# A change to a kernel

A Trainium2 kernel in raw Bass. Each change is traced through the code before it is run; then its result is given, and at the end why.

## The inputs

From the reference program:

~~~python
D_MODEL = 1024
BATCH = 1
SEQ = 1024
DEPTH = 2
SSM_WIDTH = D_MODEL // 2
SSM_GROUP = 16
SSM_GROUPS = SSM_WIDTH // SSM_GROUP
SSM_STATE = 64
DT_MIN = 1e-3
DT_MAX = 1e-1
N_HEADS = 8
QK_NOPE = 64
QK_ROPE = 32
QK_DIM = QK_NOPE + QK_ROPE
V_DIM = 64
Q_LORA = 256
KV_LORA = 128
ROPE_BASE = 10000.0
Q_BLOCK = 128
D_FF = -(-8 * D_MODEL // (3 * 256)) * 256
N_MOD = 6
EPS = 1e-6
IN_SIZES = (SSM_WIDTH, Q_LORA, KV_LORA, QK_ROPE, D_MODEL, D_MODEL)
IN_COLS = SSM_WIDTH + Q_LORA + KV_LORA + QK_ROPE + 2 * D_MODEL
kernel_name = "hybrid_s5_mla_adaln_trunk"
~~~

The reference program's inputs, by name, type and shape:

~~~text
x: float32 [1, 1024, 1024]
c: float32 [1, 1024]
positions: int32 [1, 1024]
w_ada: float32 [2, 1024, 6144]
b_ada: float32 [2, 6144]
norm1_g: float32 [2, 1024]
w_in: float32 [2, 1024, 2976]
ssm_a_re: float32 [2, 32, 64]
ssm_a_im: float32 [2, 32, 64]
ssm_log_dt: float32 [2, 32]
ssm_b_re: float32 [2, 32, 64, 16]
ssm_b_im: float32 [2, 32, 64, 16]
ssm_c_re: float32 [2, 32, 16, 64]
ssm_c_im: float32 [2, 32, 16, 64]
ssm_d: float32 [2, 512]
w_glu: float32 [2, 512, 512]
b_glu: float32 [2, 512]
w_a_out: float32 [2, 512, 1024]
q_norm_g: float32 [2, 256]
w_uq: float32 [2, 256, 768]
kv_norm_g: float32 [2, 128]
w_uk: float32 [2, 128, 512]
w_uv: float32 [2, 128, 512]
w_b_out: float32 [2, 512, 1024]
w_out: float32 [2, 1024, 1024]
norm2_g: float32 [2, 1024]
w_gate: float32 [2, 1024, 2816]
w_up: float32 [2, 1024, 2816]
w_down: float32 [2, 2816, 1024]
final_g: float32 [1024]
~~~

## The kernel

This version passes the check below. Parts that the changes do not touch are left out, as marked.

~~~python
from contextlib import ExitStack
import math
import numpy as np
import concourse.bass as bass
from concourse import mybir
from concourse.alu_op_type import AluOpType as ALU
ACT = mybir.ActivationFunctionType
F32 = mybir.dt.float32
F32R = mybir.dt.float32r
BF16 = mybir.dt.bfloat16
I32 = mybir.dt.int32
P = 128
# ... lines 13 to 21 left out
SSM_GROUP, SSM_STATE = 16, 64
DVE_CONSTS = 6
S_MAG, S_MAG8, S_AD, S_AD8, S_DT, S_K, S_T1, S_T2, S_NR, S_DEN, S_CR, S_CI, S_SCI = range(6, 19)
# ... lines 25 to 27 left out
    def __init__(self, sem, per_layer, before=0):
        self.sem, self.per_layer, self.before = sem, per_layer, before
    def at(self, l, n):
        return l * self.per_layer + (n + self.before)
# ... lines 32 to 50 left out
    for first, v in ((ROW_B_ADA, b_ada), (ROW_N1, norm1_g), (ROW_N2, norm2_g), (ROW_BGLU, b_glu), (ROW_QN, q_norm_g),
                     (ROW_KVN, kv_norm_g), (ROW_C, c), (ROW_FG, final_g[None])):
# ... lines 53 to 67 left out
def trunk(nc, x, c, positions, pos_q, row_consts, state_space, rope_const, w_first, w_ada, w_in, w_glu, w_a_out, w_uq, w_uk, w_uv,
# ... lines 69 to 71 left out
    KT = D // P
    TT = SEQ // P
    HALF = SEQ // 2
    SSM = w_glu.shape[1]
    G, N_STATE, M = SSM // SSM_GROUP, SSM_STATE, SSM_GROUP
    CH = 8
    NC = SEQ // CH
    Q_LORA, KV_LORA = w_uq.shape[1], w_uk.shape[1]
    HEADS = w_uk.shape[2] // QK_NOPE
    PAIRS = HEADS // 2
# ... lines 82 to 85 left out
    assert CH * M == P and FT % 2 == 0 and CHUNKS % 2 == 1
    U_U = 0
    U_GATE = 4
    U_CKV, U_CQ, U_KR = 20, 21, 23
# ... lines 90 to 95 stand in the diff
    U_OUT = 42
    U_FFN = 50
    UNITS = U_FFN + 3 * FT
# ... lines 99 to 101 left out
    u_dram = nc.dram_tensor("u_scratch", (P, G, CH, M), F32, kind="Internal").ap()
    y_dram = nc.dram_tensor("y_scratch", (4, P, SEQ), F32, kind="Internal").ap()
# ... lines 104 to 108 left out
    with ctx:
# ... lines 110 to 118 left out
        ident = sb("ident", [P, P])
# ... lines 120 to 136 left out
        tk = sb("tk", [P, SEQ])
# ... lines 138 to 143 left out
        d_t, ldt = (s5p[:, 4 * G * M + n * G:4 * G * M + (n + 1) * G] for n in (2, 3))
# ... lines 145 to 153 left out
        k_hi = sb("k_hi", [P, 2, SEQ], F32R)
        place(128)
        latn_lo = sb("latn_lo", [P, 3, SEQ], F32R)
        k_lo = sb("k_lo", [P, 2, SEQ], F32R)
# ... lines 158 to 162 left out
        uc = sb("uc", [P, G, CH, M])
        place(96)
        lat = sb("lat", [P, 3, SEQ])
        lat_sq = sb("lat_sq", [P, 3, SEQ])
        lat_rb = sb("lat_rb", [P, 2, SEQ])
        place(108)
        kr_t = sb("kr_t", [P, 2, SEQ])
# ... lines 170 to 190 left out
        o_hi = sb("o_hi", [P, PAIRS, SEQ], F32R)
        o_lo = sb("o_lo", [P, PAIRS, SEQ], F32R)
# ... lines 193 to 195 left out
        c_n = sb("c_n", [P, G, M])
        pw_s = sb("pw_s", [P, 2, G, CH + 1])
        sm = sb("sm", [P, 20, G])
# ... lines 199 to 203 left out
        ub = sb("ub", [P, 2, 4, P])
# ... lines 205 to 223 left out
        yt_q = sb("yt_q", [P, SEQ])
# ... lines 225 to 234 left out
        yg_hi = sb("yg_hi", [P, 4, SEQ], F32R)
        place(128)
        yg_lo = sb("yg_lo", [P, 4, SEQ], F32R)
# ... lines 238 to 262 left out
        half = sb("half", [P, SEQ])
# ... lines 264 to 271 left out
        ps = ctx.enter_context(nc.psum_tensor("ps", [P, 8, 512], F32))
        def pair(b, lo=0, hi=P):
            return ps[lo:hi, b:b + 2, :].rearrange("p a b -> p (a b)")
        credits = []
        def count(name, per_layer, before=0, credit=0):
            counter = Count(ctx.enter_context(nc.semaphore(name)), per_layer, before + credit)
            if credit:
                credits.append((counter, credit))
            return counter
# ... lines 281 to 283 left out
        w_lo_done = count("w_lo_done", UNITS, credit=1)
        unit_used = count("unit_used", UNITS, credit=1)
# ... lines 286 to 314 left out
        z_act = count("z_act", 8 + 2 * KT)
        tables_ready = count("tables_ready", 0)
        tables_stored = count("tables_stored", 48)
# ... lines 318 to 324 stand in the diff
        mod_ready = count("mod_ready", 6, 2)
# ... lines 326 to 334 left out
        lat_hi_done = count("lat_hi_done", 3)
# ... lines 336 to 342 stand in the diff
        k_hi_done = count("k_hi_done", 4 * PAIRS)
        q_hi_done = count("q_hi_done", 4 * PAIRS)
        q_ready = count("q_ready", 4 * PAIRS)
# ... lines 346 to 360 left out
        o_ready = count("o_ready", 2 * PAIRS)
        s5_loaded = count("s5_loaded", 16)
        s5_pe = count("s5_pe", 8, -1, credit=2)
# ... lines 364 to 370 stand in the diff
        toe_col_done = count("toe_col_done", 8)
        toe_mm = count("toe_mm", 8, credit=2)
        toe_ready = count("toe_ready", 8, credit=1)
        v12_mm = count("v12_mm", 8)
        rot_step = count("rot_step", 18 * 8, credit=1)
        y_gelu = count("y_gelu", 8, credit=1)
        yt_mm = count("yt_mm", 8)
        yt_ev = count("yt_ev", 8)
# ... lines 379 to 381 left out
        glu_sig = count("glu_sig", 4)
        glu_mul = count("glu_mul", 4, credit=1)
        yg_hi_done = count("yg_hi_done", 4)
        yg_ready = count("yg_ready", 4)
        gl_loaded = count("gl_loaded", 32 * KT)
        mg_free = count("mg_free", KT, credit=2)
# ... lines 388 to 400 left out
        def wait(eng, counter, l, n):
            if counter.at(l, n) > 0:
                eng.wait_ge(counter.sem, counter.at(l, n))
        def apart(eng):
            eng.sem_inc(waited.sem, 1)
# ... lines 406 to 408 left out
        def unit_ready(eng, l, n, q=0):
            eng.wait_ge(w_lo_done.sem, w_lo_done.at(l, n + 1) + 2 * q)
# ... lines 411 to 419 left out
        PLAIN = [(lambda t: t, lambda t: t)]
# ... lines 421 to 430 left out
        def split_hi(act, l, n, q=0, pieces=PLAIN):
            s = n % 2
            act.wait_ge(raw_loaded[s].sem, raw_loaded[s].at(l, 32 * (n // 2 + 1)) + 32 * q)
            if l or n:
                act.wait_ge(unit_used.sem, unit_used.at(l, n - 1) + 2 * q)
            for dst, src in pieces:
                last = act.activation(dst(whi[:, s, :]), src(raw[:, s, :]), ACT.Copy)
            last.then_inc(w_hi_done.sem, 1)
        def split_lo(pool, l, n, q=0, pieces=PLAIN):
            s = n % 2
            pool.wait_ge(w_hi_done.sem, w_hi_done.at(l, n + 1) + 2 * q)
            for dst, src in pieces:
                last = pool.tensor_tensor(dst(wlo[:, s, :]), src(raw[:, s, :]), dst(whi[:, s, :].bitcast(F32)),
                                          ALU.subtract)
            last.then_inc(w_lo_done.sem, 1)
        def load_unit(sp, l, n, parts, q=0):
            s = n % 2
            if l or n:
                sp.wait_ge(w_lo_done.sem, w_lo_done.at(l, n - 1) + 2 * q)
# ... lines 450 to 452 left out
        def products(pe, outs, w_h, w_l, xs, first, last):
            for o, (x_h, _) in zip(outs, xs):
                pe.matmul(o, w_h, x_h, start=first, stop=False)
            for o, (_, x_l) in zip(outs, xs):
                pe.matmul(o, w_h, x_l, start=False, stop=False)
# ... lines 458 to 472 stand in the diff
            if step < 0 or step >= STEPS:
# ... lines 474 to 489 left out
        def tile_products(pe, s, bank, hi, lo, kts, n_cols=P, col=0, first=True, last=True):
            kts = list(kts)
            view_h = whi[:, s, :].rearrange("p (k n) -> p k n", n=n_cols)
            view_l = wlo[:, s, :].rearrange("p (k n) -> p k n", n=n_cols)
            for wk, xk in kts:
                end = products(pe, [ps[:, bank, :], ps[:, bank + 1, :]], view_h[:, wk, col:col + P],
                               view_l[:, wk, col:col + P], halves(hi, lo, xk),
                               first and wk == kts[0][0], last and wk == kts[-1][0])
            return end
# ... lines 499 to 503 left out
        def _(sp):
# ... lines 505 to 528 left out
            for l in range(DEPTH):
# ... lines 530 to 545 left out
                for side, table in enumerate((tq, tk)):
                    sp.dma_start(rope_dram[side], table[:, :]).then_inc(tables_stored.sem, 16)
                sp.wait_ge(c_stored.sem, 16)
                wait(sp, sq_mm, l, 2)
# ... lines 550 to 561 stand in the diff
                        m, k = n // KT + 2, n % KT
                        load_ada(l, m, k, ada_used.at(l, n - 1))
# ... lines 564 to 571 left out
                for t in range(2 * KT + 4):
                    if t < 2 * KT:
                        gate_unit(U_GATE + t, t)
                    else:
# ... lines 576 to 582 stand in the diff
                sp.dma_start(mask[:, :, :], mask_dram).then_inc(tables_loaded.sem, 16)
                wait(sp, yt_stored, l, 64)
                apart(sp)
                for side, table in enumerate((tq, tk)):
# ... lines 587 to 594 left out
                def glu_units():
                    for a in range(2):
# ... lines 597 to 608 stand in the diff
                        wait(sp, o_norm, l, n - 1)
                        apart(sp)
# ... lines 611 to 616 stand in the diff
                    if i:
                        row_scales(i - 1, 1)
# ... lines 619 to 622 left out
                    else:
                        wait(sp, side_mm, l, 10 * PAIRS)
                        apart(sp)
                        wait(sp, q_ready, l, 4 * PAIRS)
                        apart(sp)
# ... lines 628 to 634 stand in the diff
                    load_unit(sp, l, U_MERGE + t, [(dst[:, 0:4, :], w_a_out[l][:, col].rearrange("(k p) n -> p k n", p=P)),
                                                   (dst[:, 4:8, :], w_b_out[l][:, col].rearrange("(k p) n -> p k n", p=P))])
                def out_unit(t):
                    load_unit(sp, l, U_OUT + t, tile_unit(t, w_out[l], slice(t * P, (t + 1) * P)))
# ... lines 639 to 645 left out
                    return [(raw[:, n % 2, k * 4 * P:(k + 1) * 4 * P], src[k]) for k in range(2)]
# ... lines 647 to 652 stand in the diff
                    wait(sp, side, l, 16 * KT)
                    apart(sp)
                for t in range(KT):
                    wait(sp, mg_free, l, t)
# ... lines 657 to 663 left out
                for t in range(KT):
# ... lines 665 to 668 left out
                    if t == 0:
                        wait(sp, unit_used, l, U_OUT)
# ... lines 671 to 675 left out
                def chunk_units(cc, q, tile, after_first=None):
                    n = U_FFN + 4 + 6 * cc
                    for a in range(2):
                        for w_i, w in enumerate((w_gate, w_up)):
                            first = tile + 2 + 2 * cc + a
# ... lines 681 to 684 left out
                    for d in range(2):
                        first = tile + 2 * cc
# ... lines 687 to 708 left out
        def _(pool):
            pool.memset(ident[:, :], 0.0).then_inc(pool_const.sem, 1)
# ... lines 711 to 725 left out
            for t in range(2):
                split_lo(pool, 0, U_U + t)
# ... lines 728 to 734 stand in the diff
                        return v[:, grp, :].unsqueeze(2).broadcast_to([P, 4, CH, M])
# ... lines 736 to 750 left out
                    def outputs():
                        (re, im), (nre, sim) = ((t[:, 0], t[:, 1]) for t in (abar_powers, pw_s))
                        step[0] += 6 if step[0] == 9 * b else 0
# ... lines 754 to 760 stand in the diff
                for b in range(8):
                    inputs, outputs = matrices(b)
# ... lines 763 to 769 stand in the diff
                split_lo(pool, l, U_KR, 0, KR)
                split_lo(pool, l, U_HEAD, 0, HEAD)
                split_lo(pool, l, U_HEAD + 1, 0, HEAD)
                wait(pool, w_lo_done, l, U_HEAD + 2)
# ... lines 774 to 780 stand in the diff
                    wait(pool, q_hi_done, l, n + 1)
                    pool.tensor_tensor(q_lo[:, head, half_cols(t)], q_f[:, half_cols(t)],
                                       q_hi[:, head, half_cols(t)].bitcast(F32), ALU.subtract).then_inc(q_ready.sem, 1)
# ... lines 784 to 788 left out
                def head_lo(i, head):
                    rows, n = slice(64 * head, 64 * head + 64), 2 * i + head
                    wait(pool, o_hi_done, l, n + 1)
                    pool.tensor_tensor(o_lo[rows, i, :], o_un[rows, :], o_hi[rows, i, :].bitcast(F32), ALU.subtract)\
# ... lines 793 to 808 stand in the diff
                        if i + 1 < PAIRS:
                            split_lo(pool, l, U_HEAD + 2 * (i + 1) + u, 0, HEAD)
                        else:
                            split_lo(pool, l, U_GLU + u)
# ... lines 813 to 818 left out
                    if i + 1 < PAIRS:
                        for t in range(2):
                            query_lo(QE, i + 1, t)
                        wait(pool, q_ready, l, 4 * i + 6)
# ... lines 823 to 826 left out
                    if i:
# ... lines 828 to 841 stand in the diff
                    split_lo(pool, l, U_OUT + n + 2)
# ... lines 843 to 866 left out
        def _(pe):
# ... lines 868 to 875 left out
            def mean_squares(l, o):
                occ, half = divmod(o, 2)
# ... lines 878 to 892 left out
            for l in range(DEPTH):
# ... lines 894 to 916 left out
                for k in range(U_FIRST):
                    wait(pe, h_ready, l, h_number(1, k) + 1)
                    last = u_products(k, range(4, CH))
                    if k % 2:
                        last.then_inc(unit_used.sem, 1)
                for k in range(U_FIRST, KT):
                    wait(pe, h_ready, l, h_number(1, k) + 1)
                    last = u_products(k, U_STEPS)
                    if k % 2:
                        last.then_inc(unit_used.sem, 1)
                def batch_transposes(b):
# ... lines 928 to 931 left out
                    if b >= 3 and b % 2:
                        wait(pe, yt_ev, l, b - 1)
                    for side in range(2):
                        for g in range(4):
                            src = (be, m_v2)[side][:, j, g, :, :]
# ... lines 937 to 943 stand in the diff
                    last.then_inc(s5_tr.sem, 1)
                def batch_states(b):
# ... lines 946 to 951 left out
# ... lines 952 to 958 stand in the diff
                    for jj in range(CH):
                        lo = (CH - 1 - jj) * M
                        last = pe.matmul(ps[:, 6, jj * 4 * M:(jj + 1) * 4 * M], shift[:, lo:lo + P],
                                         toe_col[:, :, :].rearrange("p g m -> p (g m)"), start=True, stop=True)
                    last.then_inc(toe_mm.sem, 1)
                def batch_outputs(b):
                    j = b % 2
                    wait(pe, mat_step, l, 9 * b + 9)
                    wait(pe, toe_ready, l, b + 1)
                    wait(pe, rot_step, l, 18 * b + 18)
                    wait(pe, y_gelu, l, b)
# ... lines 970 to 990 left out
                def half_unit(u, b, half):
                    end = tile_products(pe, u % 2, b, h_hi, h_lo, [(k, k) for k in range(4 * half, 4 * half + 4)],
                                        first=(half == 0), last=(half == 1))
                    if half:
                        end[1].then_inc(unit_used.sem, 1)
                for t in range(2 * KT):
                    unit_ready(pe, l, U_GATE + t)
                    wait(pe, z_act, l, 2 * t + 2 if t < 2 else 7 + t)
                    for half in range(2):
                        half_unit(U_GATE + t, 2 * (t % 2), half)
                        if t == 1 and half == 0:
                            wait(pe, z_act, l, 8)
                        s5_part(2 * t + half)
# ... lines 1004 to 1010 stand in the diff
# ... lines 1011 to 1025 left out
                wait(pe, z_act, l, 7 + 2 * KT)
                latent_unit(U_CKV)
                wait(pe, z_act, l, 8 + 2 * KT)
# ... lines 1029 to 1041 stand in the diff
                    unit_ready(pe, l, u)
                    w_h, w_l = whi[:, u % 2, :], wlo[:, u % 2, :]
                    for k in range(2):
                        end = products(pe, [ps[:, bank, :]], w_h[:, k * P:(k + 1) * P], w_l[:, k * P:(k + 1) * P],
                                       [halves(latn_hi, latn_lo, k)[t]], k == 0, k == 1)
                    end[0].then_inc(side_mm.sem, 1)
# ... lines 1048 to 1051 left out
                def values(i, t, bank):
                    s = (U_HEAD + 2 * i + 1) % 2
                    unit_ready(pe, l, U_HEAD + 2 * i + 1)
                    for a in range(4):
                        tok = slice((4 * t + a) * P, (4 * t + a + 1) * P)
                        o = ps[:, bank, a * P:(a + 1) * P]
                        pe.matmul(o, latn_hi[:, 2, tok], whi[:, s, 256:384], start=True, stop=False)
                        pe.matmul(o, latn_hi[:, 2, tok], wlo[:, s, 256:384], start=False, stop=False)
                        last = pe.matmul(o, latn_lo[:, 2, tok], whi[:, s, 256:384], start=False, stop=True)
                    last.then_inc(side_mm.sem, 1)
                def scores(step):
                    i, g = divmod(step, 2 * TT)
                    head = g // TT
                    q = slice((g % TT) * P, (g % TT + 1) * P)
                    b = 2 * (step % 2)
                    if g % TT == 0:
# ... lines 1068 to 1074 stand in the diff
                        kk = half_cols(t)
                        first = pe.matmul(ps[:, b + t, :], q_hi[:, head, q], k_hi[:, head, kk], start=True, stop=False)
                        if g == 6:
                            first.then_inc(unit_used.sem, 1)
                        pe.matmul(ps[:, b + t, :], q_hi[:, head, q], k_lo[:, head, kk], start=False, stop=False)
                        last = pe.matmul(ps[:, b + t, :], q_lo[:, head, q], k_hi[:, head, kk], start=False, stop=True)
                    last.then_inc(s_mm.sem, 1)
# ... lines 1082 to 1088 stand in the diff
                        for k in range(4):
# ... lines 1090 to 1093 left out
                def outputs(n, part):
                    i, m = divmod(n // 2, 4)
                    head = m // 2
                    if n % TT == 0:
                        wait(pe, side_out, l, 10 * i + 7 + part)
# ... lines 1099 to 1112 left out
                for t in range(2):
# ... lines 1114 to 1123 stand in the diff
                    if step < STEPS:
# ... lines 1125 to 1128 left out
                    if side:
                        kind, i, t = side
                        wait(pe, side_out, l, side_number(*side))
# ... lines 1132 to 1140 left out
                for a in range(2):
                    unit_ready(pe, l, U_GLU + a)
                    for kts in (Y_ORDER[:2], Y_ORDER[2:]) if a == 0 else (Y_ORDER,):
                        if a == 0:
                            wait(pe, y_ready, l, 2 if kts[0] == 0 else 4)
                        for nn in range(2):
                            if 2 * a + nn == 3:
                                wait(pe, o_sum, l, 4 * PAIRS)
                            for k in kts:
# ... lines 1150 to 1166 stand in the diff
                    for k in range(KT):
                        if n == 0:
                            wait(pe, mg_ready, l, KT if k == KT - 1 else KT - 1)
                        end = tile_products(pe, n % 2, 2 * (n % 2), mg_hi, mg_lo, [(k, k)],
                                            first=(k == 0), last=(k == KT - 1))
                    end[1].then_inc(unit_used.sem, 1)
# ... lines 1173 to 1180 left out
                last_out(KT - 2, 1, range(KT)).then_inc(unit_used.sem, 1)
# ... lines 1182 to 1184 left out
                last_out(KT - 1, 1, range(4, KT)).then_inc(unit_used.sem, 1)
                def up_products(n, q, c_static, c_reg, tiles=(0, 1)):
                    for a in tiles:
                        for w_i in range(2):
# ... lines 1189 to 1197 left out
                            end = tile_products(pe, u % 2, b, h_hi, h_lo, [(k, k) for k in range(KT)])
# ... lines 1199 to 1270 left out
        def _(act):
            def copy(dst, src):
                return act.activation(dst, src, ACT.Copy)
# ... lines 1274 to 1313 left out
            for l in range(DEPTH):
# ... lines 1315 to 1319 left out
                for o, k in H_ORDER[5:]:
                    hidden_hi(l, o, k)
                    if (o, k) == (0, 5):
# ... lines 1323 to 1333 stand in the diff
                    if n < CH - 1:
                        wait(act, u_mm, l, n + 1)
                    else:
# ... lines 1337 to 1348 stand in the diff
                def batch_column(b):
                    wait(act, toe_col_mm, l, b + 1)
                    copy(toe_col[:, :, :], ps[:, 6, 0:4 * M].rearrange("p (g m) -> p g m", g=4))\
# ... lines 1352 to 1357 stand in the diff
                                   ps[:, 7, :].rearrange("p (g j m) -> p j g m", g=4, m=M),
                                   ACT.Gelu_apprx_tanh).then_inc(y_gelu.sem, 1)
                def channel_rows(q):
                    for s in range(2):
                        wait(act, yt_mm, l, 2 * q + s + 1)
                        if q and s == 0:
# ... lines 1364 to 1370 stand in the diff
                        if part == 0:
# ... lines 1372 to 1378 left out
                for t in range(2 * KT):
# ... lines 1380 to 1382 left out
                    wait(act, unit_used, l, U_GATE + t + 1)
                    if t >= 2:
                        wait(act, gst_spilled[t % 2], l, 16 * (t // 2))
                    act.activation(gst[:, t % 2, :], pair(2 * (t % 2)), ACT.Sigmoid).then_inc(z_act.sem, 1)
                    wait(act, z_act, l, 9 + t)
                    act.dma_start(gate_dram[t], gst[:, t % 2, :]).then_inc(gst_spilled[t % 2].sem, 16)
                    s5_part(2 * t + 1)
# ... lines 1390 to 1397 stand in the diff
                    act.activation(std[:, side, :], ps[:, 2 * side, 0:TT], ACT.Sqrt, bias=eps_col[:, :])\
                        .then_inc(lat_std.sem, 1)
                def latent_scale(side):
                    wait(act, lat_rb_mm, l, side + 1)
                    copy(lat_rb[:, side, :], pair(2 * side)).then_inc(lat_rb_ready.sem, 1)
                def latent_hi(n):
                    wait(act, lat_t, l, n + 1)
                    copy(latn_hi[:, LATENT_ORDER[n], :], lat[:, LATENT_ORDER[n], :]).then_inc(lat_hi_done.sem, 1)
# ... lines 1406 to 1432 left out
                def value_hi(i, t, bank):
                    wait(act, side_mm, l, side_number(VS, i, t) + 1)
                    copy(v_st[:, 4 * t:4 * t + 4, 0::3, :], ps[:, bank, :].rearrange("p (k a n) -> p k a n", k=4, a=2))\
                        .then_inc(v_hi_done.sem, 1)
                def head_part(M):
# ... lines 1438 to 1440 left out
                    if i and m % 2 == 0:
                        wait(act, o_ready, l, 2 * (i - 1) + head + 1)
                    wait(act, pv_mm, l, 2 * (M + 1))
                    copy(o_un[rows, half_cols(m % 2)], ps[rest, 6, :]).then_inc(o_part.sem, 1)
                def head_hi(i, head):
                    rows = slice(64 * head, 64 * head + 64)
                    wait(act, o_norm, l, 2 * i + head + 1)
                    copy(o_hi[rows, i, :], o_un[rows, :]).then_inc(o_hi_done.sem, 1)
# ... lines 1449 to 1451 left out
                    key_hi(KE, 0, t, 2 + t)
# ... lines 1453 to 1459 stand in the diff
                    if step >= 8 and step % 4 == 0:
# ... lines 1461 to 1467 left out
                    if 2 <= step < STEPS + 2:
                        T = step - 2
# ... lines 1470 to 1593 left out
        def _(dve):
            def lo_of(out, value, hi):
                return dve.tensor_tensor(out, value, hi.bitcast(F32), ALU.subtract)
# ... lines 1597 to 1695 left out
            for l in range(DEPTH):
# ... lines 1697 to 1777 left out
                s5(dve.memset(pq[:, :, :, 0:1], 0.0), False)
# ... lines 1779 to 1787 stand in the diff
                        return powers[:, side, 2, grp, 0:8].unsqueeze(3).broadcast_to([P, 4, 8, 16])
# ... lines 1789 to 1802 left out
                def states(b):
# ... lines 1804 to 1807 left out
                                              .rearrange("p (g c) -> p g c", g=4), ALU.mult), side == 1)
# ... lines 1809 to 1815 stand in the diff
                    for side in range(2):
                        rot(dve.tensor_tensor(pq[:, side, :, 1:], rot_b[:, side, :, 0:NC - 1], g_sb[:, :, 0:NC - 1],
# ... lines 1818 to 1827 stand in the diff
                def rot(inst, linked=True):
# ... lines 1829 to 1860 left out
                def latent_lo(n):
                    a = LATENT_ORDER[n]
                    wait(dve, lat_hi_done, l, n + 1)
                    lo_of(latn_lo[:, a, :], lat[:, a, :], latn_hi[:, a, :]).then_inc(lat_ready.sem, 1)
# ... lines 1865 to 1870 left out
                latent_lo(1)
# ... lines 1872 to 1879 stand in the diff
                def query_rotated(kind, i, t, bank):
                    n = query_number(kind, i, t)
                    wait(dve, side_mm, l, side_number(kind, i, t) + 1)
                    if n >= 2:
                        wait(dve, q_ready, l, n - 1)
                    dve.tensor_tensor(q_f[:, half_cols(t)], ps[:, bank, :], tq[:, half_cols(t)], ALU.mult)\
                        .then_inc(side_out.sem, 1)
                def key_lo(kind, i, t, bank):
                    head = 1 if kind == KO else 0
                    wait(dve, k_hi_done, l, key_number(kind, i, t) + 1)
                    lo_of(k_lo[0:64, head, half_cols(t)], ps[64 * head:64 * head + 64, bank, :],
                          k_hi[0:64, head, half_cols(t)]).then_inc(side_out.sem, 1)
                def value_lo(i, t, bank):
                    wait(dve, v_hi_done, l, 2 * i + t + 1)
                    lo_of(v_st[:, 4 * t:4 * t + 4, 1:3, :], ps[:, bank, :].rearrange("p (k a n) -> p k a n", k=4, a=2),
                          v_st[:, 4 * t:4 * t + 4, 0::3, :]).then_inc(side_out.sem, 1)
                def head_sum(M):
                    i, m = divmod(M, 4)
                    rows, cols_ = slice(64 * (m // 2), 64 * (m // 2) + 64), half_cols(m % 2)
                    wait(dve, o_part, l, M + 1)
# ... lines 1900 to 1906 left out
                for t in range(2):
                    query_rotated(QE, 0, t, t)
# ... lines 1909 to 1917 stand in the diff
                        head_sum((step - 8) // 4)
# ... lines 1919 to 1926 left out
                    if 2 <= step < STEPS + 2:
                        T = step - 2
                        for t in range(2):
                            wait(dve, pt_hi_done, l, 2 * T + t + 1)
                            at = (slice(None), T // 2 % 2, slice(4 * t, 4 * t + 4), slice((T % 2) * P, (T % 2 + 1) * P))
# ... lines 1932 to 2103 left out
~~~

## The check

Each version is built for the chip and then run in the instruction-level simulator with its race detector on. The run must end, and the outputs must be finite and agree with the reference within bounds. A version can fail by a data race, a semaphore race, a deadlock, NaN or inf, wrong values, a read of memory that it has not written, or a refusal by the build. The simulator fills memory that was never written with NaN and refuses most reads of bytes that still belong to an earlier tile.

## Change 1, to the kernel above

~~~diff
--- before.py
+++ after.py
@@ -90,6 +90,7 @@
     LATENTS = ((2,), (0, 1))
     LATENT_ORDER = (2, 0, 1)
     Y_ORDER = (0, 2, 1, 3)
+    LATENT_BANK = (0, 2, 6, 4)
     U_HEAD = 24
     U_GLU = 32
     U_MERGE = 34
@@ -318,7 +319,8 @@
         tables_loaded = count("tables_loaded", 48)
         yt_stored = count("yt_stored", 64)
         yt_loaded = count("yt_loaded", 64)
-        u_spilled = count("u_spilled", 16)
+        u_low_spilled = count("u_low_spilled", 16)
+        u_rest_spilled = count("u_rest_spilled", 32)
         gst_spilled = [count("gst0_spilled", 16 * KT, credit=1), count("gst1_spilled", 16 * KT, credit=1)]
         ada_loaded = [count("ada0_loaded", 16 * 24), count("ada1_loaded", 16 * 24)]
         ada_used = count("ada_used", 48, credit=2)
@@ -336,7 +338,7 @@
         lat_ready = count("lat_ready", 3)
         kr_done = count("kr_done", 3)
         kr_hi_done = count("kr_hi_done", 2)
-        kr_ready = count("kr_ready", 2)
+        kr_ready = [count("kr0_ready", 1), count("kr1_ready", 1)]
         side_mm = count("side_mm", 10 * PAIRS)
         side_out = count("side_out", 10 * PAIRS)
         v_hi_done = count("v_hi_done", 2 * PAIRS)
@@ -364,7 +366,7 @@
         s5_dve = count("s5_dve", S5_DVE_STEPS)
         s5_act = count("s5_act", 3)
         mat_step = count("mat_step", 9 * 8, credit=1)
-        ub_loaded = [count("ub0_loaded", 16 * 4), count("ub1_loaded", 16 * 4)]
+        ub_loaded = [count("ub0_loaded", 16 * 3), count("ub1_loaded", 16 * 3)]
         s5_tr = count("s5_tr", 3 * 8)
         s5_tr_ev = count("s5_tr_ev", 3 * 8, credit=1)
         toe_col_mm = count("toe_col_mm", 8)
@@ -458,15 +460,17 @@
             return [pe.matmul(o, w_l, x_h, start=False, stop=last) for o, (x_h, _) in zip(outs, xs)]
         def halves(hi, lo, k):
             return [(hi[:, k, t * HALF:(t + 1) * HALF], lo[:, k, t * HALF:(t + 1) * HALF]) for t in range(2)]
+        S5_ORDER = (4, 5, 0, 1, 2, 3, 6, 7)
+        def first_group(b):
+            return 4 * S5_ORDER[b]
         STEPS = 2 * TT * PAIRS
         U_STEPS = (1, 2, 3, 4, 0, 5, 6, 7)
         U_BANK = (7, 0, 1, 2, 3, 4, 5, 6)
         U_FIRST = 4
-        H_ORDER = ([(0, k) for k in range(5)] + [(1, k) for k in range(4)] + [(0, k) for k in range(5, KT)]
-                   + [(1, k) for k in range(4, KT)])
+        H_ORDER = [(0, k) for k in range(5)] + [(1, k) for k in range(5)] + [(t, k) for k in range(5, KT) for t in range(2)]
         def h_number(o, k):
             return H_ORDER.index((o, k)) if o < 2 else KT * o + k
-        Y_STEPS = (STEPS - 4, STEPS - 2, STEPS, STEPS + 1)
+        Y_STEPS = (STEPS - 4, STEPS - 2, STEPS + 2, STEPS + 3)
         QE, KE, QO, VS, KO = range(5)
         def side_of(step):
             i, g = divmod(step, 2 * TT)
@@ -550,12 +554,14 @@
                 apart(sp)
                 sp.dma_start(c_bc[:, :], c_dram.broadcast_to([P, D])).then_inc(c_loaded.sem, 16)
                 def ub_load(b):
-                    wait(sp, u_spilled, l, 16)
+                    wait(sp, u_low_spilled, l, 16)
                     apart(sp)
-                    if b >= 2:
-                        wait(sp, s5_tr, l, 3 * (b - 1))
-                        apart(sp)
-                    sp.dma_start(ub[:, b % 2, :, :], u_dram[:, 4 * b:4 * b + 4].rearrange("c g j m -> c g (j m)"))\
+                    wait(sp, u_rest_spilled, l, 32)
+                    apart(sp)
+                    wait(sp, s5_tr, l, 3 * (b - 1))
+                    apart(sp)
+                    at = first_group(b)
+                    sp.dma_start(ub[:, b % 2, :, :], u_dram[:, at:at + 4].rearrange("c g j m -> c g (j m)"))\
                         .then_inc(ub_loaded[b % 2].sem, 16)
                 def ada_pair(t):
                     for n in (2 * t, 2 * t + 1):
@@ -576,7 +582,7 @@
                         latent_unit(t - 2 * KT)
                     if 3 <= t < 2 * KT + 3:
                         ada_pair(t - 3)
-                    if t >= 3 and t % 2 and (t - 3) // 2 < 8:
+                    if t >= 3 and t % 2 and 2 <= (t - 3) // 2 < 8:
                         ub_load((t - 3) // 2)
                 wait(sp, s5_pe, l, 9)
                 apart(sp)
@@ -597,12 +603,14 @@
                         src = w_glu[l][:, 2 * a * P:(2 * a + 2) * P].rearrange("(k p) n -> p k n", p=P)
                         dst = raw[:, a, :].rearrange("p (k n) -> p k n", k=4)
                         load_unit(sp, l, U_GLU + a, [(dst[:, 0:2, :], src[:, 0:2, :]), (dst[:, 2:4, :], src[:, 2:4, :])])
-                def row_scales(i, head):
+                def scales_out(i, head):
                     n = 2 * i + head
                     wait(sp, p_inv, l, n + 1)
                     apart(sp)
                     sp.dma_start(inv_dram[n].rearrange("(t p) -> p t", p=P), row_inv[:, head, :],
                                  allow_slow_non_contiguous=True).then_inc(inv_stored.sem, 16)
+                def scales_back(i, head):
+                    n = 2 * i + head
                     wait(sp, inv_stored, l, 16 * (n + 1))
                     apart(sp)
                     if i:
@@ -611,6 +619,9 @@
                     sp.dma_start(inv_bc[64 * head:64 * head + 64, :],
                                  inv_dram[n].rearrange("(o n) -> o n", o=1).broadcast_to([64, SEQ]))\
                         .then_inc(inv_loaded.sem, 16)
+                def row_scales(i, head):
+                    scales_out(i, head)
+                    scales_back(i, head)
                 head_units(0)
                 head_units(1)
                 for i in range(PAIRS):
@@ -628,7 +639,7 @@
                         for q in range(4):
                             sp.dma_start(yt[:, q, :], y_dram[q]).then_inc(yt_loaded.sem, 16)
                     row_scales(i, 0)
-                row_scales(PAIRS - 1, 1)
+                scales_out(PAIRS - 1, 1)
                 def merge_unit(t):
                     col = slice(t * P, (t + 1) * P)
                     dst = raw[:, t % 2, :].rearrange("p (k n) -> p k n", k=8)
@@ -647,6 +658,7 @@
                 apart(sp)
                 merge_unit(0)
                 merge_unit(1)
+                scales_back(PAIRS - 1, 1)
                 wait(sp, glu_mul, l, 4)
                 apart(sp)
                 for side in gst_spilled:
@@ -728,7 +740,7 @@
             for l in range(DEPTH):
                 def matrices(b):
                     j, step = b % 2, [9 * b]
-                    grp = slice(4 * b, 4 * b + 4)
+                    grp = slice(first_group(b), first_group(b) + 4)
                     def by_powers(v, powers):
                         return v[:, grp, powers].unsqueeze(3).broadcast_to([P, 4, CH, M])
                     def by_channels(v):
@@ -754,7 +766,7 @@
                         wait(pool, s5_pe, l, b)
                         combine(m_1[:, j], nre, c_st, im, c_sw, slice(1, CH + 1), ALU.subtract)
                     return inputs, outputs
-                for n in range(U_U + 2, U_GATE + 1):
+                for n in range(U_U + 2, U_GATE + 2):
                     split_lo(pool, l, n)
                 wait(pool, s5_dve, l, S5_DVE_STEPS)
                 wait(pool, tables_stored, l, 48)
@@ -763,7 +775,8 @@
                     if b:
                         split_lo(pool, l, U_GATE + 2 * b)
                     inputs()
-                    split_lo(pool, l, U_GATE + 2 * b + 1)
+                    if b:
+                        split_lo(pool, l, U_GATE + 2 * b + 1)
                     outputs()
                 for n in (U_CKV, U_CQ, U_CQ + 1):
                     split_lo(pool, l, n)
@@ -774,7 +787,7 @@
                 def rotary_lo(head):
                     wait(pool, kr_hi_done, l, head + 1)
                     pool.tensor_tensor(k_lo[64:P, head, :], kr_t[64:P, 0, :], k_hi[64:P, head, :].bitcast(F32),
-                                       ALU.subtract).then_inc(kr_ready.sem, 1)
+                                       ALU.subtract).then_inc(kr_ready[head].sem, 1)
                 def query_lo(kind, i, t):
                     n = query_number(kind, i, t)
                     head = 1 if kind == QO else 0
@@ -793,16 +806,13 @@
                         .then_inc(o_ready.sem, 1)
                 for t in range(2):
                     query_lo(QE, 0, t)
-                wait(pool, q_ready, l, 2)
-                rotary_lo(0)
-                wait(pool, kr_ready, l, 1)
                 for i in range(PAIRS):
                     for t in range(2):
                         query_lo(QO, i, t)
                     if i == 0:
                         wait(pool, q_ready, l, 4)
                         rotary_lo(1)
-                        wait(pool, kr_ready, l, 2)
+                        wait(pool, kr_ready[1], l, 1)
                     if i:
                         head_lo(i - 1, 0)
                     for u in range(2):
@@ -828,14 +838,17 @@
                         wait(pool, o_ready, l, 2 * i)
                         apart(pool)
                 head_lo(PAIRS - 1, 0)
+                wait(pool, o_ready, l, 2 * PAIRS - 1)
+                apart(pool)
+                split_lo(pool, l, U_MERGE)
+                wait(pool, w_lo_done, l, U_MERGE + 1)
+                apart(pool)
                 head_norm(PAIRS - 1, 1)
                 head_lo(PAIRS - 1, 1)
                 wait(pool, o_ready, l, 2 * PAIRS)
                 apart(pool)
-                apart(pool)
-                with pool.Fori(0, 4) as i:
-                    for j in range(2):
-                        split_lo(pool, l, U_MERGE + j, i)
+                for n in range(1, KT):
+                    split_lo(pool, l, U_MERGE + n)
                 split_lo(pool, l, U_OUT)
                 split_lo(pool, l, U_OUT + 1)
                 for n in range(KT - 2):
@@ -937,7 +950,10 @@
                             last = pe.transpose(ps[:, 4 + side, g * P:(g + 1) * P],
                                                 src.rearrange("p j m -> p (j m)"), ident[:, 0:P])
                         last.then_inc(s5_tr.sem, 1)
-                    wait(pe, ub_loaded[j], l, 16 * (b // 2 + 1))
+                    if b >= 2:
+                        wait(pe, ub_loaded[j], l, 16 * (b // 2))
+                    else:
+                        wait(pe, z_act, l, 8)
                     wait(pe, toe_ready, l, b)
                     for g in range(4):
                         last = pe.transpose(ps[:, 6, g * P:(g + 1) * P], ub[:, j, g, :], ident[:, 0:P])
@@ -952,7 +968,7 @@
                     last.then_inc(v12_mm.sem, 1)
                     for g in range(4):
                         last = pe.matmul(ps[:, 6, g * M:(g + 1) * M], be[:, j, g, :, :].rearrange("p j m -> p (j m)"),
-                                         c_n[:, 4 * b + g, :], start=True, stop=True)
+                                         c_n[:, first_group(b) + g, :], start=True, stop=True)
                     last.then_inc(toe_col_mm.sem, 1)
                 def batch_shifts(b):
                     wait(pe, toe_col_done, l, b + 1)
@@ -1004,7 +1020,7 @@
                 def latent_unit(u):
                     unit_ready(pe, l, u)
                     for half in range(2):
-                        half_unit(u, 2 * (u - U_CKV), half)
+                        half_unit(u, LATENT_BANK[u - U_CKV], half)
                         if u < U_CQ + 1:
                             s5_part(32 + 2 * (u - U_CKV) + half)
                 def latent_squares(side):
@@ -1029,13 +1045,13 @@
                 latent_unit(U_CQ)
                 channel_rows(3)
                 latent_squares(0)
-                wait(pe, yt_ev, l, 8)
+                wait(pe, toe_ready, l, 8)
+                wait(pe, y_gelu, l, 8)
                 latent_unit(U_CQ + 1)
                 latent_scale(0)
                 latent_squares(1)
                 latent_scale(1)
-                wait(pe, toe_ready, l, 8)
-                wait(pe, y_gelu, l, 8)
+                wait(pe, yt_ev, l, 8)
                 latent_unit(U_KR)
                 def queries(kind, i, t, bank):
                     u = U_HEAD + 2 * i + (kind == QO)
@@ -1068,7 +1084,7 @@
                         wait(pe, q_ready, l, 4 * i + 2 * head + 2)
                         wait(pe, side_out, l, 10 * i + (10 if head else 4))
                     if step in (0, TT):
-                        wait(pe, kr_ready, l, 1 + head)
+                        wait(pe, kr_ready[head], l, 1)
                     if step >= 2:
                         wait(pe, p_exp, l, step - 1)
                     for t in range(2):
@@ -1082,7 +1098,7 @@
                 def transposes(T):
                     wait(pe, p_exp, l, T + 1)
                     if T == 0:
-                        wait(pe, side_out, l, 6)
+                        wait(pe, side_out, l, 7)
                     for t in range(2):
                         if T:
                             wait(pe, pt_ready[t], l, T)
@@ -1114,10 +1130,10 @@
                     queries(QE, 0, t, t)
                 for t in range(2):
                     keys(0, t, 2 + t)
-                queries(QO, 0, 0, 4)
-                queries(QO, 0, 1, 5)
+                queries(QO, 0, 0, 6)
+                queries(QO, 0, 1, 7)
                 wait(pe, kr_done, l, 2)
-                values(0, 0, 6)
+                values(0, 0, 4)
                 for step in range(STEPS + 4):
                     if 2 <= step < STEPS + 2:
                         transposes(step - 2)
@@ -1150,17 +1166,18 @@
                                 end = glu_products(a, nn, k)
                             if kts[-1] == Y_ORDER[-1]:
                                 end[1].then_inc((glu_mm, unit_used)[nn].sem, 1)
-                wait(pe, o_ready, l, 2 * PAIRS)
-                apart(pe)
-                with pe.Fori(0, 4) as i:
-                    for j in range(2):
-                        unit_ready(pe, l, U_MERGE + j, i)
-                        pe.wait_ge(mg_free.sem, mg_free.at(l, j - 1) + 2 * i)
-                        tile_products(pe, j, 4 * j + 2, o_hi, o_lo, [(4 + k, k) for k in range(4)])
-                        if j == 0:
-                            wait(pe, yg_ready, l, 4)
-                        end = tile_products(pe, j, 4 * j, yg_hi, yg_lo, [(k, k) for k in range(4)])
-                        end[1].then_inc(unit_used.sem, 1)
+                for t in range(KT):
+                    j = t % 2
+                    unit_ready(pe, l, U_MERGE + t)
+                    wait(pe, mg_free, l, t - 1)
+                    for k in range(PAIRS):
+                        if t == 0:
+                            wait(pe, o_ready, l, 2 * (k + 1))
+                        tile_products(pe, j, 4 * j + 2, o_hi, o_lo, [(4 + k, k)], first=(k == 0), last=(k == PAIRS - 1))
+                    if t == 0:
+                        wait(pe, yg_ready, l, 4)
+                    end = tile_products(pe, j, 4 * j, yg_hi, yg_lo, [(k, k) for k in range(4)])
+                    end[1].then_inc(unit_used.sem, 1)
                 for n in range(KT - 2):
                     unit_ready(pe, l, U_OUT + n)
                     wait(pe, wo_ev, l, n - 1)
@@ -1323,11 +1340,11 @@
                         split_hi(act, l, U_U + 2)
                 wait(act, s5_loaded, l, 16)
                 act.activation(sm[:, S_DT, :], ldt, ACT.Exp).then_inc(s5_act.sem, 1)
+                split_hi(act, l, U_U + 3)
                 wait(act, s5_dve, l, S5_EXP_READY)
                 act.activation(sm[:, S_MAG:S_MAG + 2, :], sm[:, S_AD:S_AD + 2, :], ACT.Exp).then_inc(s5_act.sem, 1)
                 wait(act, s5_dve, l, S5_ANGLES_READY)
                 act.activation(trig[:, :, :], sm[:, 0:6, :], ACT.Sin).then_inc(s5_act.sem, 1)
-                split_hi(act, l, U_U + 3)
                 split_hi(act, l, U_GATE)
                 wait(act, x_spilled, l, 16)
                 for n, j in enumerate(U_STEPS):
@@ -1337,12 +1354,14 @@
                         wait(act, unit_used, l, U_GATE)
                     copy(uc[:, :, j, :], ps[:, U_BANK[j], :].rearrange("p (g m) -> p g m", m=M)).then_inc(z_act.sem, 1)
                 wait(act, z_act, l, 8)
-                act.dma_start(u_dram, uc[:, :, :, :]).then_inc(u_spilled.sem, 16)
+                act.dma_start(u_dram[:, 0:8], uc[:, 0:8, :, :]).then_inc(u_low_spilled.sem, 16)
+                act.dma_start(u_dram[:, 24:32], uc[:, 24:32, :, :]).then_inc(u_rest_spilled.sem, 16)
+                act.dma_start(u_dram[:, 8:16], uc[:, 8:16, :, :]).then_inc(u_rest_spilled.sem, 16)
                 split_hi(act, l, U_GATE + 1)
                 def batch_transposed(b):
-                    if b == 0:
-                        wait(act, u_spilled, l, 16)
                     for s, (dst, bank) in enumerate(((mt_1, 4), (mt_2, 5), (ut, 6))):
+                        if b == 0 and s == 2:
+                            wait(act, u_low_spilled, l, 16)
                         wait(act, s5_tr, l, 3 * b + s + 1)
                         copy(dst[:, b % 2, :, :], ps[:, bank, :].rearrange("p (g n) -> p g n", g=4))\
                             .then_inc(s5_tr_ev.sem, 1)
@@ -1352,6 +1371,8 @@
                         .then_inc(toe_col_done.sem, 1)
                 def batch_outputs(b):
                     wait(act, s5_pe, l, b + 2)
+                    if b == 0:
+                        wait(act, u_rest_spilled, l, 32)
                     if b >= 2 and b % 2 == 0:
                         wait(act, yt_mm, l, b)
                     act.activation(yc[:, :, (b % 2) * 4 * M:(b % 2 + 1) * 4 * M].rearrange("p j (g m) -> p j g m", m=M),
@@ -1364,7 +1385,7 @@
                             wait(act, yt_stored, l, 16 * q)
                         copy(yt_q[:, half_cols(s)], ps[:, 4 + s, :]).then_inc(yt_ev.sem, 1)
                     wait(act, yt_ev, l, 2 * q + 2)
-                    act.dma_start(y_dram[q], yt_q[:, :]).then_inc(yt_stored.sem, 16)
+                    act.dma_start(y_dram[S5_ORDER[2 * q] // 2], yt_q[:, :]).then_inc(yt_stored.sem, 16)
                 def s5_part(h):
                     b, part = divmod(h - 2, 4)
                     if 0 <= b < 8:
@@ -1390,8 +1411,8 @@
                 def latent(n):
                     a = LATENT_ORDER[n]
                     wait(act, unit_used, l, U_CKV + n + 1)
-                    copy(lat[:, a, :], pair(2 * n))
-                    act.activation(lat_sq[:, a, :], pair(2 * n), ACT.Square,
+                    copy(lat[:, a, :], pair(LATENT_BANK[n]))
+                    act.activation(lat_sq[:, a, :], pair(LATENT_BANK[n]), ACT.Square,
                                    scale=math.sqrt(D / (Q_LORA, Q_LORA, KV_LORA)[a])).then_inc(lat_sq_ready.sem, 1)
                 def latent_rms(side):
                     wait(act, lat_ss, l, side + 1)
@@ -1453,7 +1474,7 @@
                 rotary_key(0)
                 for t in range(2):
                     query_hi(QO, 0, t)
-                value_hi(0, 0, 6)
+                value_hi(0, 0, 4)
                 rotary_key(1)
                 for step in range(STEPS + 5):
                     i, g = divmod(step, 2 * TT)
@@ -1779,9 +1800,8 @@
                 s5(dve.memset(shift[:, P:], 0.0), False)
                 s5(dve.tensor_copy(shift[:, 0:P], ident[:, :]))
                 assert n_s5[0] == S5_DVE_STEPS, n_s5[0]
-                wait(dve, u_spilled, l, 16)
                 def rotations(b):
-                    grp = slice(4 * b, 4 * b + 4)
+                    grp = slice(first_group(b), first_group(b) + 4)
                     def fine(side):
                         return powers[:, side, 1, grp, :].unsqueeze(2).broadcast_to([P, 4, 8, 16])
                     def coarse(side):
@@ -1809,7 +1829,7 @@
                     rot(dve.tensor_tensor(t2, t0, t1, ALU.add))
                     for g in range(4):
                         rot(dve.tensor_tensor_scan(out=g_sb[:, g, :],
-                                                   data0=sm[:, S_MAG8, 4 * b + g:4 * b + g + 1].broadcast_to([P, NC]),
+                                                   data0=sm[:, S_MAG8, first_group(b) + g:first_group(b) + g + 1].broadcast_to([P, NC]),
                                                    data1=z_tmp[:, 2, g, :], initial=0.0, op0=ALU.mult, op1=ALU.add),
                             g == 3)
                     wait(dve, s5_pe, l, b + 1)
@@ -1818,10 +1838,12 @@
                                               ALU.mult), False)
                     assert n_rot[0] == 18 * (b + 1)
                     wait(dve, toe_mm, l, b + 1)
+                    if b == 0:
+                        wait(dve, u_rest_spilled, l, 32)
                     for g in range(4):
                         last = dve.scalar_tensor_tensor(
                             toe[:, j, g, :].rearrange("p (j m) -> p j m", m=M),
-                            ident[:, 0:P].rearrange("p (j m) -> p j m", m=M), d_t[:, 4 * b + g:4 * b + g + 1],
+                            ident[:, 0:P].rearrange("p (j m) -> p j m", m=M), d_t[:, first_group(b) + g:first_group(b) + g + 1],
                             ps[:, 6, :].rearrange("p (j g m) -> p g j m", g=4, m=M)[:, g], ALU.mult, ALU.add)
                     last.then_inc(toe_ready.sem, 1)
                 n_rot = [0]
@@ -1872,8 +1894,8 @@
                 latent_lo(2)
                 wait(dve, unit_used, l, U_KR + 1)
                 wait(dve, tables_loaded, l, 48)
-                dve.tensor_tensor(kr_t[64:P, 0, :], pair(6, 0, 64), tk[0:64, :], ALU.mult).then_inc(kr_done.sem, 1)
-                dve.tensor_tensor(kr_t[64:P, 1, :], pair(6, 64, P), tk[64:P, :], ALU.mult).then_inc(kr_done.sem, 1)
+                dve.tensor_tensor(kr_t[64:P, 0, :], pair(4, 0, 64), tk[0:64, :], ALU.mult).then_inc(kr_done.sem, 1)
+                dve.tensor_tensor(kr_t[64:P, 1, :], pair(4, 64, P), tk[64:P, :], ALU.mult).then_inc(kr_done.sem, 1)
                 def key_rotated():
                     wait(dve, kr_done, l, 2)
                     dve.tensor_tensor(kr_t[64:P, 0, :], kr_t[64:P, 0, :], kr_t[64:P, 1, :], ALU.add).then_inc(kr_done.sem, 1)
@@ -1909,9 +1931,11 @@
                 key_rotated()
                 for t in range(2):
                     key_lo(KE, 0, t, 2 + t)
+                wait(dve, kr_hi_done, l, 1)
+                lo_of(k_lo[64:P, 0, :], kr_t[64:P, 0, :], k_hi[64:P, 0, :]).then_inc(kr_ready[0].sem, 1)
                 for t in range(2):
-                    query_rotated(QO, 0, t, 4 + t)
-                value_lo(0, 0, 6)
+                    query_rotated(QO, 0, t, 6 + t)
+                value_lo(0, 0, 4)
                 for step in range(STEPS + 5):
                     i, g = divmod(step, 2 * TT)
                     if step >= 8 and step % 4 == 0:
~~~

### Trace

1. Hunks in order.
 - `LATENT_BANK` (0,2,6,4) is new.
 - `u_spilled` becomes `u_low_spilled` (16) and `u_rest_spilled` (32).
 - `kr_ready` becomes two one-count semaphores, and `ub_loaded` drops to 3 loads per buffer.
 - `S5_ORDER`/`first_group`, `H_ORDER` and `Y_STEPS` are new or altered.
 - SP: `ub_load` runs only for b 2 to 7, and `row_scales` is split, its last half moving behind two merge loads.
 - Pool: `U_GATE + 1` is split earlier, `rotary_lo(0)` leaves, and `U_MERGE` is split before the last `head_norm`.
 - PE: groups are permuted, latent/query/value banks swapped, `transposes` waits for 7, and the merge loop is unrolled with per-pair `o_ready`.
 - ACT: `split_hi(U_U + 3)` moves, three spills replace one, and waits are placed later.
 - DVE: group indices change, `rotations` loses its wait, and the rotary low part is added.

2. Group order. `first_group` gives 16, 20, 0, 4, 8, 12, 24, 28. Pool's `grp`, PE's `c_n`, DVE's `grp`, `S_MAG8` and `d_t` all take it. Output pair q goes to `y_dram[S5_ORDER[2 * q] // 2]`, which is 2, 0, 1, 3 for q = 0 to 3. Pair 0 holds groups 16 to 23, channels 256 to 383, so tile 2 is right. The load back waits for all 64 of `yt_stored`, so permuted stores do no harm.

3. Who writes `ub` for batches 0 and 1? No DMA does, and groups 16 to 23 are never spilled. PE instead waits `z_act` 8, so `ub` must be the bytes of `uc` groups 16 to 23. `uc` is 32·128·4 = 16384 bytes per partition; those groups are bytes 8192 to 12287, and `ub` is 2·4·128·4 = 4096 bytes. The sizes match and the per-partition layout (g, j, m) is the same. The addresses stand in left-out lines. The three spills cover exactly the other 12 KiB, and the new waits guard `ut`, `toe` and `yc`. At 4 KiB each (`yc` and `toe` inferred from their views), four tiles fill `uc`. That agreement supports the aliasing, but the lines themselves cannot be quoted.

4. Refills. b=2 waits low 16, rest 32 and `s5_tr` 3, which is batch 0's third transpose; b=7 waits 18, the end of batch 5. PE waits 16·(b//2): 16 for b=2 and 3, 48 for b=6 and 7. Per-layer 48 fits three loads. Two DMAs share `u_rest_spilled`, and only the full 32 is awaited. The Trainium skill's DMA page says only the full count means all data landed, and full is what is used.

5. Is the removed `wait(dve, u_spilled, l, 16)` missed? DVE writes `z_tmp`, `g_sb` and `rot_b` before the new wait. `pq` was already memset before the old wait, so it lies outside. The 16 KiB of `uc` is accounted for by `ut`, `ub`, `toe` and `yc`; `toe` is written after `u_rest_spilled` 32. ACT's first `yc` write follows the same wait, and `ut` follows `u_low_spilled`.

6. `H_ORDER` now has 5 + 5 + 6 = 16 distinct entries. PE waits `h_number(1, k) + 1`; for k=4 that is 10 with (0,4) at 5, for k=5 it is 12 with (0,5) at 11, for k=7 it is 16. Both halves precede every combined product. ACT reaches `(0, 5)` at index 10, after (1,0) to (1,4), so the release of early units does not wait on later work.

7. `split_hi(U_U + 3)` needs units 0 and 1 used, which rest on (1,0) to (1,3). ACT has finished its hidden tiles by then. Pool's early `U_GATE + 1` needs ACT after the eight `uc` copies, and those rest on PE's u products, not on Pool's matrices. The loop range 2 to 5, then both splits only when b is nonzero, gives units 2, 3, 4, 5, 6, 7 and on, each once.

8. Latent banks. CQ+1 goes to 6 and 7 after `toe_ready` 8 and `y_gelu` 8, the last readers there. KR goes to 4 and 5 after `yt_ev` 8, the last channel-row reader. ACT's `latent` uses `pair(LATENT_BANK[n])`, and DVE's `kr_t` reads `pair(4, ...)`. `latent_scale` still uses 0 to 3.

9. Then QO goes into 6 and 7. Their old reader is ACT's copy and square of CQ+1, which `latent_squares(1)` consumes before. The value part goes into 4 after `kr_done` 2. DVE and ACT read 6 + t and 4 to match. `side_out` order is QE 2, KE 4, QO 6, VS 7, so `transposes` at T=0 needs 7 to reuse a bank the values held; it has 7. `outputs` also starts at 7.

10. Rotary low for head 0. DVE waits `kr_hi_done` 1; ACT's `rotary_key(0)` follows DVE's earlier `key_rotated()`, so no cycle shows. Both inputs start at partition 64, the same quadrant, which keeps clear of the hang described by the skill's VectorE page. `lo_of` does the bitcast itself. PE waits `kr_ready[head]` at 1 for steps 0 and TT. Pool's removed waits concerned only its own removed work.

11. Late scales. `merge_unit(1)` needs `U_GLU + 1` split by Pool, which occurs in the i = PAIRS−1 pass before the last head. So `scales_back` is reached, and its `o_norm` wait of 6 is already met. `Y_STEPS` ends at STEPS+3, inside `range(STEPS + 5)`.

12. Could Pool's `split_lo(U_MERGE)` before `head_norm(PAIRS - 1, 1)` deadlock? It needs ACT's `split_hi(U_MERGE)`. `head_hi` waits for `o_norm`; if ACT issues the last `head_hi` first, Pool and ACT block each other. That ACT sequence is left out. Unit `U_GLU` is released on PE behind `unit_ready` and `y_ready`, so the printed part allows progress.

13. PE's merge at t=0 writes banks 2 and 3 with `o_ready` 2 rather than 8. Is a GLU result still there? The GLU bank map and ACT's sigmoid order are left out. `unit_ready` for `U_MERGE` also gates it, through ACT and Pool. Start and stop fall on k=0 and k=3. Waits on 2, 4, 6, 8 cover the four pairs, and `mg_free` equals the former value at each t.

14. No printed line gives a failure. Steps 12 and 13 remain exposed: a deadlock would rank first, being certain on every schedule if the hidden order is adverse, then a PSUM race. The riskiest new access is `ub` read without a load; `wait(pe, z_act, l, 8)` orders it after the `uc` copies, and the sizes match exactly. The forecast is a pass, with moderate confidence.

Verdict before the run: it passes the check (chance of passing: 64 in 100).

### Result

The version failed with a data race.

~~~text
PsumBankConflict: PSUM bank conflict (core 0): PE WRITE(ps) and the earlier Activation READ(ps) both use PSUM bank 2, partitions 0-31, and nothing orders them: the earlier instruction is Activation instruction #488 and engine PE is only synchronized with Activation instructions through #487.
Prior Instruction I-20114 : ACT Activation wait:S[unit_used]>=34 out=[dt.float32@glu_s_126_set+1024:[[2048, 128], [1, 1024]]] in=[dt.float32@ps_set+1024:[[4096, 128], [1, 1024]], dt.float32@pcol_53_set+65:[[87, 128], [1, 1]], 1, 0] func=ActivationFunctionType.Sigmoid  update:S[glu_sig]++1
Current Instruction I-6567 :  PE Matmult wait:S[o_ready]>=2 out=[dt.float32@ps_set+1024:[[4096, 128], [1, 512]]] in=[dt.float32r@o_hi_98_set:[[4096, 128], [1, 512]], dt.float32r@whi_67_set+512:[[2048, 128], [1, 128]]] start_tensor_calc=True stop_tensor_calc=False tile_size=(128, 128) tile_position=(0, 0) 
~~~

## Trying a fix

Step 13 asked whether a GLU result still stood in banks 2 and 3. Activation #488, the sigmoid behind `unit_used` 34 (`U_GLU` released, plus credit), reads them, and nothing orders PE's write behind `o_ready` 2 after that read: PE is synchronized only through #487. PE needs `glu_sig` 2; waiting `o_ready` 8 would undo the split.

~~~diff
--- before.py
+++ after.py
@@ -1171,4 +1171,6 @@
                     unit_ready(pe, l, U_MERGE + t)
                     wait(pe, mg_free, l, t - 1)
+                    if t == 0:
+                        wait(pe, glu_sig, l, 2)
                     for k in range(PAIRS):
                         if t == 0:
~~~

The second sigmoid's increment now precedes PE's first write to banks 2 and 3. Its inputs come from GLU products that PE issued earlier, so no cycle should arise. Banks 0 and 1, and later tiles, already stand behind `yg_ready` 4. The count 2 assumes the likely sigmoid order of the left-out lines. A second fault among the many moved waits could still be hidden, which is the larger risk. Chance of passing: 82 in 100.

The patched version passed the check.

The run confirms that `glu_sig` 2 closes the conflict and brings no deadlock; the patched version was not run on a chip. It cures the fault. The count 2 rests on left-out ACT lines, as the forecast says, though the message shows the sigmoid updating `glu_sig`. Given up is only the overlap of the first `o_hi` products with that sigmoid; the per-pair `o_ready` waits and the unrolled loop stay.

## Why change 1 failed

The deciding rule is the PSUM bank conflict in the check. The Trainium skill's PSUM page agrees: two engines on one bank and quadrant collide, reads turn wrong and an error is raised. Before the change, `wait(pe, o_ready, l, 2 * PAIRS)` came first, and likely covered the sigmoid through an ACT `head_hi` issued after it. The start matmul may also overwrite unread GLU sums. A chip is exposed too (not run).

The trace in hindsight. Step 13 stood at the right place and asked the right question, "Is a GLU result still there?", then moved on with "`unit_ready` for `U_MERGE` also gates it, through ACT and Pool". That gate was never evaluated. `split_hi` for unit 34 waits for `unit_used.at(l, n - 1)`, which promises that PE finished `U_GLU`, not that anyone read its result. The old order rested on `o_ready` 8, awaited by PE before the merge and by Pool before it split `U_MERGE`, and the change leaves neither in front of the bank 2 write: PE reaches 8 only at the last pair, and Pool splits `U_MERGE` after 7. Losing that order should have demanded a replacement ahead of the bank 2 write, where `yg_ready` 4 comes only after the `o_hi` products.

Step 14 then named `ub` as the riskiest access and forecast a pass although step 13 was open. Step 12's possible deadlock is not a fault: the patched version keeps those Pool lines, and it ran to the end.

To carry over. When a wait before a PSUM write is removed, moved or split into earlier per-piece waits, evaluate each remaining wait numerically and check that it implies the bank's last reader on another engine has finished. A weight-slot release shows that the producing matmuls are done; it does not by itself show that anyone has read their result.
